# A change to a kernel

A Trainium2 kernel in Tile. Each change is traced through the code before it is run; then its result is given, and at the end why.

## The inputs

From the reference program:

~~~python
D_MODEL = 1024
BATCH = 1
SEQ = 1024
DEPTH = 1
GRID_W = 64
CTX_LEN = 256
HEAD_DIM = 64
N_Q_HEADS = 8
N_KV_HEADS = 2
GROUP = N_Q_HEADS // N_KV_HEADS
WINDOW = 128
BLOCK = 128
ROPE_THETA = 10000.0
N_FOURIER_GROUPS = 4
FOURIER_GROUP_CH = 128
FOURIER_W = N_FOURIER_GROUPS * FOURIER_GROUP_CH
Q_W = N_Q_HEADS * HEAD_DIM
KV_W = N_KV_HEADS * HEAD_DIM
IN_W = Q_W + 2 * KV_W + FOURIER_W + 2 * D_MODEL
D_FF = 2816
CONV_WIDTH = 3
EPS = 1e-6
NEG = -1e30
kernel_name = "hybrid_swa_fnet_convffn_dit_block"
_drawn_inputs = setup_inputs
def setup_inputs(seed: int = 0) -> dict:
    key = jax.random.key(seed)
    ks = jax.random.split(key, 19)
    f32 = jnp.float32
    D = D_MODEL
    def nrm(k, shape, s):
        return jax.random.normal(k, shape, f32) * s
    return {
        'x': nrm(ks[0], (BATCH, SEQ, D), 1.0),
        'c': nrm(ks[1], (BATCH, D), 1.0),
        'ctx': nrm(ks[2], (BATCH, CTX_LEN, D), 1.0),
        'c_ctx': nrm(ks[3], (D,), 1.0),
        'w_mod': nrm(ks[4], (DEPTH, D, 6 * D), 0.5 * D ** -0.5),
        'b_mod': nrm(ks[5], (DEPTH, 6 * D), 0.01),
        'g_pre1': 1.0 + nrm(ks[6], (DEPTH, D), 0.05),
        'g_post1': 1.0 + nrm(ks[7], (DEPTH, D), 0.05),
        'g_pre2': 1.0 + nrm(ks[8], (DEPTH, D), 0.05),
        'g_post2': 1.0 + nrm(ks[9], (DEPTH, D), 0.05),
        'w_in': nrm(ks[10], (DEPTH, D, IN_W), D ** -0.5),
        'sink': nrm(ks[11], (DEPTH, N_Q_HEADS), 0.5),
        'w_pa': nrm(ks[12], (DEPTH, Q_W, D), Q_W ** -0.5),
        'w_pf': nrm(ks[13], (DEPTH, FOURIER_W, D), FOURIER_W ** -0.5),
        'w_out': nrm(ks[14], (DEPTH, D, D), D ** -0.5),
        'w_up': nrm(ks[15], (DEPTH, D, 2 * D_FF), D ** -0.5),
        'conv_w': nrm(ks[16], (DEPTH, CONV_WIDTH, D_FF), CONV_WIDTH ** -0.5),
        'conv_b': nrm(ks[17], (DEPTH, D_FF), 0.01),
        'w_down': nrm(ks[18], (DEPTH, D_FF, D), D_FF ** -0.5),
    }
def setup_inputs(seed=0):
    import zlib
    import numpy as np
    out = dict(_drawn_inputs(seed))
    spreads = {}
    factors = {'b_mod': 3.678,
     'g_pre1': 3.364,
     'g_post1': 3.702,
     'g_pre2': 2.998,
     'g_post2': 3.798,
     'sink': 64.0,
     'conv_b': 28.297}
    for name, (base, spread) in spreads.items():
        noise = np.random.default_rng([zlib.crc32(name.encode()), seed]).standard_normal(out[name].shape)
        drawn = base * np.exp(spread * noise) if base else spread * noise
        out[name] = __import__('jax').numpy.asarray(drawn.astype(out[name].dtype))
    for name, factor in factors.items():
        out[name] = (out[name] * factor).astype(out[name].dtype)
    return out
~~~

## The kernel

This version passes the check below. Parts that the changes do not touch are left out, as marked.

~~~python
import math
from contextlib import ExitStack
import numpy as np
import concourse.bass as bass
import concourse.tile as tile
from concourse import mybir
from concourse._compat import with_exitstack
F = mybir.dt.float32
R = mybir.dt.float32r
AF = mybir.ActivationFunctionType
ALU = mybir.AluOpType
AX = mybir.AxisListType
P = 128
D = 1024
S = 1024
# ... lines 16 to 30 left out
def block_kernel(ctx: ExitStack, tc: tile.TileContext, t: dict, out: bass.AP, dbg: dict):
# ... lines 32 to 48 left out
    store = nc.sync.dma_start
# ... lines 50 to 61 left out
    def mm3(ps, a, b, start, stop):
        (ah, al), (bh, bl) = a, b
        nc.tensor.matmul(ps, ah, bh, start=start, stop=False, skip_group_check=True)
        nc.tensor.matmul(ps, ah, bl, start=False, stop=False, skip_group_check=True)
        nc.tensor.matmul(ps, al, bh, start=False, stop=stop, skip_group_check=True)
# ... lines 67 to 79 left out
    sga_d, sgf_d = dscr("sga_d", [D, S]), dscr("sgf_d", [D, S])
    mf_d = dscr("mf_d", [D, S])
    x1_d = dscr("x1_d", [S, D])
    gt_d = dscr("gt_d", [2, P, D])
# ... lines 84 to 122 left out
    MOV = {"P1": "B11", "P2": "B21", "P3": "B22", "P4": "T4n", "P5": "T1", "P6": "T2", "P7": "T3"}
    OPS = ("B11", "B21", "T2", "T1", "T3", "T4n", "B22")
    def hb_tiles(hp, ops, n, ta="ha", tb="hb"):
# ... lines 126 to 131 left out
    def hb_puts(hb, o, srcs, eng=None):
        for i, ks in ((0, slice(0, 3)), (1, slice(3, 4))):
            for c, src in srcs.items():
                split(*(x[i][:, :, c * P:(c + 1) * P] for x in hb[o]), src.rearrange("p (k n) -> p k n", k=4)[:, ks, :], eng)
    def hb_part(hb, o, cs, k0, k1, eng=None):
        for c, src in cs.items():
            for i, (a, b) in enumerate(((0, 3), (3, 4))):
                a, b = max(a, k0), min(b, k1)
                if a < b:
                    split(*(x[i][:, a - 3 * i:b - 3 * i, c * P:(c + 1) * P] for x in hb[o]),
                          src[:, a * P:b * P].rearrange("p (k n) -> p k n", n=P), eng)
    def moving(hb):
        return {o: [[a[:, 0, :], a[:, 1, :], a[:, 2, :], b[:, 0, :]] for a, b in hb[o]] for o in hb}
# ... lines 145 to 156 left out
    def wino(pairs, items, psf, hooks, slots=False, seng=None):
# ... lines 158 to 211 left out
        def do_mm(j, p, ks=None):
            d, (_, _, nm, hb, nk) = st[j], pairs[j]
# ... lines 214 to 217 left out
            bh, bl = hb[MOV[p]]
# ... lines 219 to 274 left out
        def run2(k0, k1):
            for k in range(k0, k1):
# ... lines 277 to 311 left out
        def main(k):
# ... lines 313 to 315 left out
            after(k)
        def after(k):
            for fn in later.pop(k, ()):
                fn()
            if post.get(k):
                fn = post.pop(k)()
                if fn:
                    later.setdefault(k + 2, []).append(fn)
        def run(k0, k1):
            for k in range(k0, k1):
# ... lines 326 to 330 left out
            if k1 == m:
                after(m)
        def mm(k, ks=None):
            do_mm(*items[k], ks)
        def evac(k, late=False):
            post[k + 1] = do_evac(*items[k])
            if not late:
                after(k)
# ... lines 339 to 342 left out
        return run, lead, main, do_load, do_conv, do_add, mm, evac, after, st
    psA = pool("psA", 1, space=PSUM)
    def ps(name):
        return psA.tile([P, 512], F, tag="ps", name=name, bufs=8)
    for r0 in range(0, VROWS, P):
# ... lines 348 to 350 left out
        pv = ps(f"pv{r0}")
# ... lines 352 to 357 left out
    hb = hb_tiles(hbp, ("B11", "T1"), 4, "ga", "gb")
# ... lines 359 to 366 left out
    hraw = {}
# ... lines 368 to 432 left out
                eng.tensor_scalar(out=o, in0=i, scalar1=a, scalar2=b, op0=ALU.mult, op1=ALU.add)
    def x_turn(tk):
        pt[tk] = transpose8(xs[tk], ps, f"x{tk}")
    pt = {}
    def x_raw(tk):
        hraw[tk, 1] = s(f"hr{tk}1")
        copy(hraw[tk, 1], pt[tk][1])
    def x_first(tk, ks=range(4), kh=0, eng=None):
        if ks[0] == 0:
            hraw[tk, kh] = s(f"hr{tk}{kh}")
        affine(hraw[tk, kh], pt[tk][kh], kh, eng, ks)
    def x_second(tk, ks, eng):
        affine(hraw[tk, 1], hraw[tk, 1], 1, eng, ks)
    modp = {}
    sel0 = misc.tile([P, P], F, name="sel0")
    nc.vector.tensor_scalar_mul(sel0, ones, sel[:, 0:1])
    def mod_rows(q, ks):
        if ks[0] == 0:
            modp[q] = ps(f"mr{q}")
        for k in ks:
            g = k % 4 * 32
            nc.tensor.matmul(modp[q][g:g + 32, :], sv32[:, k, :], wms[q, k], start=k < 4, stop=k >= 4, skip_group_check=True)
    def mod_copy(q):
        rows = s(f"mc{q}")
        nc.vector.tensor_copy(rows, modp[q])
        modp[q] = rows
    def mod_turn(q):
        pm = ps(f"pm{q}")
        for i in range(4):
            nc.tensor.matmul(pm[:, 2 * i:2 * i + 2], modp[q][:, i * P:(i + 1) * P], sel, start=True, stop=True)
        modp[q] = pm
    def mod_vec(q):
        k0, ks = 2 * q, slice(2 * q, 2 * q + 2)
        for c in range(2):
            add(sx[:, c, ks], modp[q][:, c:4:2], vec[:, VSH1 + k0:VSH1 + k0 + 2])
            add(ax[:, c, ks], modp[q][:, 4 + c:8:2], vec[:, VSC1 + k0:VSC1 + k0 + 2])
            nc.vector.scalar_tensor_tensor(out=ax[:, c, ks], in0=ax[:, c, ks], scalar=1.0, in1=vec[:, VG1 + k0:VG1 + k0 + 2],
                                           op0=ALU.add, op1=ALU.mult)
    w_in = t["w_in"]
    ropet = [[misc.tile([P, 512], F, tag=f"rope{i}{h}", name=f"rope{i}{h}") for h in range(2)] for i in range(2)]
    def rope_load():
        for i in range(2):
            for h in range(2):
                load(out=ropet[i][h], in_=t["rope"][i, :, h * 512:(h + 1) * 512])
    SWAP = [(i + 16) % 32 for i in range(32)]
    def w_quads(w, c1, c2):
        def ld(key, q):
            c, kh = (c1, c2)[int(key[1]) - 1], int(key[2]) - 1
            load(out=q.rearrange("p (k c) -> p k c", k=4),
                 in_=w[kh * 512:(kh + 1) * 512, c:c + P].rearrange("(k p) c -> p k c", p=P))
        return ld
    def raw_evac(post, name):
        def ev(q, pst, sn):
            d = s(f"c{q}_{name}")
            if sn is None:
                copy(d, pst)
            else:
                add(d, pst, sn)
            return lambda: post(q // 10 - 1, q % 10 - 1, d)
        return ev
    def rope_split(src, h, name, dst, r):
        sh = s(f"sh{name}")
        nc.vector.stream_shuffle(sh, src, SWAP)
        mul(sh, sh, ropet[1][h], nc.gpsimd)
        mul(src, src, ropet[0][h])
        add(src, src, sh, nc.gpsimd)
        def done():
            hi, lo = s(f"rh{name}", R), s(f"rl{name}", R)
            split(hi, lo, src)
            for d, part in zip(dst, (hi, lo)):
                store(out=d[r:r + P, h * 512:(h + 1) * 512], in_=fbits(part))
        return done
    def post_kv(m, h, d):
        if m == 0:
            return rope_split(d, h, f"k{h}", (kh_d, kl_d), 0)
        store(out=v_d[:, h * 512:(h + 1) * 512], in_=d)
    def post_q(j):
        def post(m, h, d):
            return rope_split(d, h, f"q{j + m}{h}", (qh_d, ql_d), (j + m) * P)
        return post
# ... lines 513 to 519 stand in the diff
        def post(m, h, d):
            ft[j + m, h] = d
        return post
    mov = moving(hb)
    def w_in_pair(c1, c2, post, nm):
        return (w_quads(w_in, c1, c2), raw_evac(post, nm), nm, mov, 4)
    def g_pair(j):
        return w_in_pair(GA0 + j * P, GF0 + j * P, post_g(j), f"g{j}")
    pairs = []
    for j in range(6):
        pairs.append(g_pair(j))
        if j == 2:
            pairs.append(w_in_pair(K0, V0, post_kv, "kv"))
        if j in (2, 4):
            pairs.append(w_in_pair(Q0 + (j - 2) * P, Q0 + (j - 1) * P, post_q(j - 2), f"q{j - 2}"))
    pairs += [w_in_pair(F0 + j * P, F0 + (j + 1) * P, post_f(j), f"f{j}") for j in (0, 2)]
    pairs += [g_pair(j) for j in (6, 7)]
    items = wino_items(len(pairs), START)
    hooks = {}
# ... lines 539 to 554 stand in the diff
            for k in range(4):
                nc.tensor.matmul(pc[:, k:k + 1], rows[:, k * P:(k + 1) * P], sel[:, 0:1], start=True, stop=True)
            ks = slice(h * 4, h * 4 + 4)
            if w == 0:
                add(s2[:, ks], pc[:, :4], vec[:, VSH2 + h * 4:VSH2 + h * 4 + 4])
            else:
# ... lines 561 to 567 stand in the diff
    wmt, rowp = {}, {}
    def ada_load(g, ks, spare=True):
        for k in ks:
            if k < 6 and spare:
                if k % 3 == 0:
                    st_.append(hbp.tile([P, 3, 512], F, tag="ha", name=f"wa{g}{k}", bufs=10))
                wmt[g, k] = st_[-1][:, k % 3, :]
                load(out=wmt[g, k], in_=w_mod[k * P:(k + 1) * P, groups[g][0]:groups[g][0] + 512])
            else:
                wmt[g, k] = wm_load(k, groups[g][0])
    def ada_rows(g, half):
        if half == 0:
            rowp[g] = ps(f"ar{g}")
        for k in range(half * 4, half * 4 + 4):
            o = k % 4 * 32
            nc.tensor.matmul(rowp[g][o:o + 32, :], sv32[:, k, :], wmt[g, k], start=k < 4, stop=k >= 4, skip_group_check=True)
    def ada_copy(g):
# ... lines 585 to 599 stand in the diff
        ss = tiny(f"css{i}", 2, 8)
        for h in range(2):
            load(out=xt[h], in_=t["ctx"][i * P:(i + 1) * P, h * 512:(h + 1) * 512])
            junk = s(f"jc{i}{h}")
            nc.scalar.activation(out=junk, in_=xt[h], func=AF.Square, accum_out=ss[:, h:h + 1])
        r = rstd_of(ss, f"c{i}")
        for h in range(2):
            nc.vector.tensor_scalar_mul(xt[h], xt[h], r)
        cxt[i] = xt
    def ctx_turn(i):
        for kh, pt in enumerate(transpose8(cxt[i], ps, f"c{i}")):
            for k in range(4):
                kk = kh * 4 + k
                if i == 0 and k % 2 == 0:
                    hcr[kk // 2] = s(f"hcr{kk // 2}")
                o = (kk % 2) * L + i * P
                o, a, b = hcr[kk // 2][:, o:o + P], ax[:, 1, kk:kk + 1], sx[:, 1, kk:kk + 1]
                if kh == 0:
                    nc.scalar.activation(out=o, in_=pt[:, k * P:(k + 1) * P], func=AF.Identity, scale=a, bias=b)
                else:
                    nc.vector.tensor_scalar(out=o, in0=pt[:, k * P:(k + 1) * P], scalar1=a, scalar2=b, op0=ALU.mult, op1=ALU.add)
    def ctx_split():
        for j in range(4):
            hc[j] = (s(f"hch{j}", R), s(f"hcl{j}", R))
            split(*hc[j], hcr[j])
    fold = {}
    tu = small.tile([P, 12], F, tag="tu", name="tu")
    tu2 = small.tile([P, 8], F, tag="tu2", name="tu2")
    pt_ = small.tile([P, 16], F, tag="pt_", name="pt_")
    def fold_group(g):
        f0, f1 = ft[g, 0], ft[g, 1]
        for h in range(2):
            for e in range(2):
                o = g * 4 + h * 2 + e
                nc.vector.tensor_reduce(out=pt_[:, o:o + 1], in_=ft[g, h][:, e::2], op=ALU.add, axis=AX.X)
        o = g * 4
        sub(tu[:, g:g + 1], pt_[:, o:o + 1], pt_[:, o + 1:o + 2])
        sub(tu2[:, g:g + 1], pt_[:, o + 2:o + 3], pt_[:, o + 3:o + 4])
        add(tu[:, g:g + 1], tu[:, g:g + 1], tu2[:, g:g + 1])
        fe, fo = s(f"fe{g}"), s(f"fo{g}")
        add(fe[:, 1:], f0[:, 1:], f1[:, :0:-1], nc.gpsimd)
        sub(fo[:, 1:], f0[:, 1:], f1[:, :0:-1], nc.gpsimd)
        nc.vector.tensor_copy(tu[:, 4 + g:5 + g], fe[:, 256:257])
        nc.vector.tensor_copy(tu[:, 8 + g:9 + g], fo[:, 256:257])
        fold[g] = []
        for w, src in enumerate((fe, fo)):
            d = s(f"fd{g}{w}")
            for e, op in enumerate((add, sub) if w == 0 else (sub, add)):
                op(d[:, e * 256 + 1:e * 256 + 256], src[:, 1:256], src[:, 511:256:-1], nc.gpsimd if w else None)
                if w == 0:
                    op(d[:, e * 256:e * 256 + 1], f0[:, 0:1], f1[:, 0:1])
                else:
                    nc.vector.memset(d[:, e * 256:e * 256 + 1], 0.0)
            fold[g].append(d)
    NI = len(items)
    where = {it: k for k, it in enumerate(items)}
    NP = len(pairs)
    for g in range(4):
        at(where[NP - 4 + g // 2, "P3"] + 2 + g % 2, lambda g=g: fold_group(g))
    at(NI - 14, lambda: ctx_norm(0))
    at(NI - 13, lambda: ctx_norm(1))
    at(NI - 10, lambda: ctx_turn(0))
    at(NI - 8, lambda: ctx_turn(1))
    at(NI - 6, ctx_split)
    vT, dtr = [], {}
    def late_loads(i):
        if i == 0:
            c128.append(s("c128"))
            load(out=c128[0][:, :2 * P], in_=t["dftc"])
            alt.append(s("alt"))
            load(out=alt[0], in_=t["alt"].to_broadcast([P, 512]))
        elif i == 1:
            for j in range(4):
                wkv[j] = s(f"wkv{j}")
                load(out=wkv[j].rearrange("p (k c) -> p k c", k=2),
                     in_=w_in[j * 256:(j + 1) * 256, K0:K0 + 256].rearrange("(k p) c -> p k c", p=P))
        elif i == 2:
            for j in range(4):
                wr = wkv[j]
                wkv[j] = (s(f"wkvh{j}", R), s(f"wkvl{j}", R))
# ... lines 680 to 689 left out
    for i, k in enumerate((14, 11)):
        at(NI - k, lambda i=i: late_loads(i))
    run, lead, main, pre, conv, sums, mm, evac, after, st = wino(pairs, items, ps, hooks, seng=nc.vector)
    with tc.manual_schedule():
# ... lines 694 to 711 left out
        hb.update(hb_tiles(hbp, [o for o in OPS if o not in hb], 10))
        mov.update(moving(hb))
# ... lines 714 to 742 left out
        hb_part(hb, "B11", {c: hraw[c, 0] for c in (0, 2, 1, 3)}, 0, 2)
# ... lines 744 to 752 left out
            x_first(tk, (2, 3), 0, alt_(tk))
        mm(1, range(2))
        conv(2, "P1")
        hb_part(hb, "B11", {c: hraw[c, 0] for c in (0, 2, 1, 3)}, 2, 4)
        mm(2, range(2))
        mod_rows(2, range(8))
        ada_load(1, range(KT))
        mm(0, range(2, 4))
        mod_copy(2)
        mod_turn(2)
        mm(1, range(2, 4))
        mod_vec(2)
        engs = (nc.vector, None, None, nc.vector)
        b21 = {c: hraw[c, 1] for c in (0, 1, 3, 2)}
        for c in range(4):
            x_second(c, (0, 1), engs[c])
        mod_rows(3, range(4))
        mm(2, range(2, 4))
        mod_rows(3, range(4, 8))
        ada_load(2, range(KT))
        hb_part(hb, "B21", b21, 0, 2)
        conv(0, "P2")
        mod_copy(3)
        mod_turn(3)
        x_square(4)
        x_square(5)
        mod_vec(3)
        def turn(tk, kh):
            p_ = ps(f"ptx{tk}{kh}")
            for k in range(4):
                nc.tensor.transpose(p_[:, k * P:(k + 1) * P], xs[tk][kh][:, k * P:(k + 1) * P], ident)
            pt.setdefault(tk, {})[kh] = p_
        def t1(c, eng=None):
            sub(hraw[c, 0], hraw[c + 4, 0], hraw[c, 0], eng)
        for c in range(4):
            x_second(c, (2, 3), engs[c])
        hb_part(hb, "B21", b21, 2, 4)
        mm(3)
        x_norm(4)
        for tk in (4, 5):
            x_scale(tk, 0, nc.vector)
        conv(1, "P2")
        x_square(6)
        x_square(7)
        for tk in (4, 5):
            turn(tk, 0)
        conv(2, "P2")
        mm(4)
        x_norm(6)
        for tk in (6, 7):
            x_scale(tk, 0, nc.vector)
        for tk in (4, 5):
            x_first(tk, range(4), 0, alt_(tk))
        ada_rows(0, 0)
        for tk in (6, 7):
            turn(tk, 0)
        for tk in (6, 7):
            x_first(tk, range(4), 0, alt_(tk))
        mm(5)
        ada_rows(0, 1)
        for c in range(4):
            t1(c)
        sums(0, "S1")
        hb_puts(hb, "T1", {c: hraw[c, 0] for c in range(4)})
        conv(0, "P5")
        ada_copy(0)
        ada_load(3, range(KT))
        for tk in range(4, 8):
            x_scale(tk, 1, None)
        ada_rows(1, 0)
        ada_rows(1, 1)
        ada_copy(1)
        ada_load(4, range(KT))
        for tk in (4, 5):
            turn(tk, 1)
        for j in range(3):
            evac(j)
        for j in range(3, 6):
            evac(j, True)
        sums(1, "S1")
# ... lines 833 to 839 stand in the diff
        sums(2, "S1")
        conv(2, "P5")
        for tk in (6, 7):
            x_first(tk, range(4), 1)
        mm(7)
        ada_rows(2, 0)
        for j in range(3):
            sums(j, "S3")
            sums(j, "S2")
# ... lines 849 to 855 stand in the diff
        ada_copy(2)
# ... lines 857 to 883 stand in the diff
            sub(hraw[c, 0], hraw[c, 1], hraw[c, 0])
        for k in range(-12, 12):
# ... lines 886 to 897 stand in the diff
        for k in range(15, 17):
            lead(k)
            mm(k)
            evac(k)
    run(17, NI - 5)
    with tc.manual_schedule():
        lead(NI - 5)
        lead(NI - 4)
        mm(NI - 5)
        evac(NI - 5)
        for i in range(3, 5):
# ... lines 909 to 914 stand in the diff
        for j in range(4):
            wh, wl = wkv[j]
            for k in range(2):
                for m in range(2):
                    o = k * 256 + m * P
                    mm3(pkv[m][:, :L], (wh[:, o:o + P], wl[:, o:o + P]), tuple(x[:, k * L:(k + 1) * L] for x in hc[j]),
                        j == 0 and k == 0, j == 3 and k == 1)
        c128, alt = c128[0], alt[0]
        ptu = ps("ptu")
        nc.tensor.matmul(ptu[:, :8], c128[:, :P], tu[:, :8], start=True, stop=True)
        nc.tensor.matmul(ptu[:, 8:12], c128[:, P:2 * P], tu[:, 8:12], start=True, stop=True)
        mm(NI - 2)
        mm(NI - 1)
        misc.release()
        hbp.release()
        mid = pool("mid", 1, side="right")
        miscA = pool("miscA", 1, side="left")
        def m2(name, dtype=F):
            return mid.tile([P, 512], dtype, tag="m", name=name, bufs=28)
        def mp(name, w, dtype=F):
            return mid.tile([P, 640], dtype, tag="p", name=name, bufs=12)[:, :w]
        def m4(name, dtype=F):
            return mid.tile([P, 1024], dtype, tag="l", name=name, bufs=6)
        dtab = {}
        def dft_table(w):
            for j in range(2):
                if w == 0:
                    hi, lo = m2(f"dth{w}{j}", R), m2(f"dtl{w}{j}", R)
                else:
                    hi, lo = mp(f"dth{w}{j}", 512, R), mp(f"dtl{w}{j}", 512, R)
                split(hi, lo, dtr[w, j])
                dtab[w, j] = (hi, lo)
        kst = []
        for kv in range(NKV):
            kt_ = m4(f"kst{kv}", R)
            load(out=fbits(kt_[0:64, :]), in_=kh_d[kv * 64:(kv + 1) * 64, :])
            load(out=fbits(kt_[64:128, :]), in_=kl_d[kv * 64:(kv + 1) * 64, :])
            kst.append(kt_)
        mask = miscA.tile([P, 1152], F, tag="mask", name="mask")
        load(out=mask, in_=t["mask"])
        snk = miscA.tile([P, NH], F, tag="snk", name="snk")
        load(out=snk, in_=t["sink"].to_broadcast([P, NH]))
        dft_table(0)
        kcs = s("kcs", R)
        split(kcs[:, :L], kcs[:, L:], pkv[0][:, :L])
        vcT = s("vcT")
        copy(vcT[:, :L], pkv[1][:, :L])
        tuo = small.tile([P, 12], F, tag="tuo", name="tuo")
        nc.vector.tensor_copy(tuo, ptu[:, :12])
        kc = m2("kc", R)
        for kv in range(NKV):
            load(out=fbits(kc[0:64, kv * L:(kv + 1) * L]), in_=fbits(kcs[kv * 64:(kv + 1) * 64, :L]))
            load(out=fbits(kc[64:128, kv * L:(kv + 1) * L]), in_=fbits(kcs[kv * 64:(kv + 1) * 64, L:]))
        for j in range(2):
            dtr[1, j] = s(f"dt1{j}")
            load(out=dtr[1, j], in_=t["dft"][1, j * P:(j + 1) * P, :])
        nsnk = miscA.tile([P, NH], F, tag="nsnk", name="nsnk")
        nc.vector.tensor_scalar_mul(nsnk, snk, -1.0)
        after(NI - 2)
# ... lines 974 to 980 stand in the diff
        return psB.tile([P, 512], F, tag=tag, name=name, bufs=bufs)
    vst = {}
    def v_stack(i, src):
        pv = ps1(f"pvs{i}", "pt")
        for k in range(2):
            nc.tensor.transpose(pv[:, k * P:(k + 1) * P], src[:, k * P:(k + 1) * P], ident)
        vt = m2(f"vst{i}", R)
        hi = vt.rearrange("p (b x d) -> p b x d", b=4, x=2)
        pvv = pv[:, :256].rearrange("p (b d) -> p b d", b=4)
        copy(hi[:, :, 0, :], pvv)
        sub(hi[:, :, 1, :], pvv, fbits(hi[:, :, 0, :]))
        vst[2 * i] = (vt, 0)
        vst[2 * i + 1] = (vt, 2 * P)
    four, chan = {}, {}
    def dft_chan(g):
        chan[g] = []
        for w in range(2):
            pa_ = ps1(f"pab{g}{w}", "pt")
            for j in range(4):
                nc.tensor.matmul(pa_[:, j * P:(j + 1) * P], fold[g][w][:, j * P:(j + 1) * P], c128[:, w * P:(w + 1) * P], start=True, stop=True)
            hi, lo = s(f"abh{g}{w}", R), s(f"abl{g}{w}", R)
            split(hi, lo, pa_)
            chan[g].append((hi, lo))
    pqs = {}
    def dft_pos(g, wide=False):
        if wide:
            pp = psB.tile([P, 1024], F, tag="ss", name=f"ppq{g}", bufs=2)
            pq = pqs[g] = [pp[:, :512], pp[:, 512:]]
        else:
            pq = pqs[g] = [ps1(f"ppq{g}{w}") for w in range(2)]
        for w in range(2):
            for e in range(2):
                for j in range(2):
                    c, cs = e * 2 + j, slice(e * 256, e * 256 + 256)
                    mm3(pq[w][:, cs], tuple(x[:, c * P:(c + 1) * P] for x in chan[g][w]), tuple(x[:, cs] for x in dtab[w, j]), j == 0, j == 1)
    def dft_out(g):
        pq = pqs[g]
        tmp = s(f"ftm{g}")
        o0, o1 = s(f"fr0{g}"), s(f"fr1{g}")
        for w, e in ((0, 0), (1, 1)):
            cs = slice(e * 256, e * 256 + 256)
            m = 4 + 4 * w + g
            nc.vector.scalar_tensor_tensor(out=tmp[:, cs], in0=alt[:, :256], scalar=tuo[:, m:m + 1], in1=pq[w][:, cs], op0=ALU.mult, op1=ALU.add)
        sub(o0[:, 0::2], tmp[:, :256], pq[1][:, :256])
        sub(o0[:, 1::2], pq[0][:, 256:], tmp[:, 256:])
        add(o1[:, 510:0:-2], tmp[:, 1:256], pq[1][:, 1:256])
        add(o1[:, 511::-2], pq[0][:, 256:], tmp[:, 256:])
        nc.vector.tensor_copy(o1[:, 0:1], tuo[:, g:g + 1])
        for h, o in ((0, o0), (1, o1)):
            four[g, h] = (s(f"fh{g}{h}", R), s(f"fl{g}{h}", R))
            split(*four[g, h], o, None if g == 3 else nc.gpsimd)
    aT = {(kv, h): m4(f"aT{kv}{h}") for kv in range(NKV) for h in range(2)}
    def att_load(b, kv):
        nm = f"{b}{kv}"
        qs = []
        for i, src in enumerate((qh_d, ql_d)):
            q_ = miscA.tile([P, 512], R, tag="q", name=f"qs{nm}{i}", bufs=6)
            for half in range(2):
                load(out=fbits(q_[half * 64:half * 64 + 64, :]).rearrange("p (g q) -> p g q", g=GRP),
                     in_=src[kv * 256:(kv + 1) * 256, b * P:(b + 1) * P].rearrange("(g d) q -> d g q", d=HD))
            qs.append(q_)
        return qs
    class Unit:
        def __init__(self, b, kv):
            self.b, self.kv, self.nm = b, kv, f"{b}{kv}"
            self.k0, self.k1 = max(0, b - 1), min(NT, b + 2)
            self.nl = (self.k1 - self.k0) * P
            self.w = self.nl + L
            mo = P if b == 0 else 0
            self.mk = mask[:, 640:640 + self.w] if b == NT - 1 else mask[:, mo:mo + self.w]
            self.tiles = list(range(self.k0, self.k1)) + [8, 9]
            self.qs = att_load(b, kv)
            self.pt, self.parts = {}, {}
        def score(self, g):
            lo = 512 - self.nl
            if g == 0:
                self.mx = tiny(f"mx{self.nm}", 4, 16)
            ssc = psB.tile([P, 1024], F, tag="ss", name=f"ss{self.nm}{g}", bufs=2)
            for i in range(2):
                nc.tensor.matmul(ssc[:, lo:512], self.qs[i][:, g * P:(g + 1) * P], kst[self.kv][:, self.k0 * P:self.k1 * P], start=i == 0, stop=i == 1)
# ... lines 1061 to 1115 left out
    def pf_load(i):
        j, h = divmod(i, 2)
        if j < KT:
# ... lines 1119 to 1121 left out
            load(out=pfs[i], in_=sgf_d[j * P:(j + 1) * P, h * 512:(h + 1) * 512])
# ... lines 1123 to 1126 left out
    def pf_tile(i, ks):
# ... lines 1128 to 1133 left out
        if ks[-1] == 3:
            mul(pfs[i], pfp[i], pfs[i])
            store(out=mf_d[j * P:(j + 1) * P, h * 512:(h + 1) * 512], in_=pfs[i])
# ... lines 1137 to 1170 left out
    def pa_load(j, h, alloc):
        pal[j, h] = (alloc(f"sga{j}{h}"), alloc(f"mf{j}{h}"))
        for x, src in zip(pal[j, h], (sga_d, mf_d)):
# ... lines 1174 to 1267 left out
    def ps(name):
        return psC.tile([P, 512], F, tag="ps", name=name, bufs=8)
# ... lines 1270 to 1278 left out
    def wo_load(k, h):
        raw = s(f"wor{k}{h}")
        load(out=raw, in_=t["w_out"][k * P:(k + 1) * P, h * 512:(h + 1) * 512])
        if h == 0:
            if k == 0:
                w0 = [hbl.tile([P, 3, 512], R, tag="ha", name=f"w0a{i}", bufs=4)[:, j, :] for i in range(4) for j in range(3)]
                w0s.extend(w0 + [hbl.tile([P, 1, 512], R, tag="hb", name=f"w0b{i}", bufs=4)[:, 0, :] for i in range(4)])
# ... lines 1286 to 1289 left out
    for i, (j, h) in enumerate(PA):
        if i % 2 == 0 and 4 <= i // 2 + 4 < KT:
            paw[i // 2 + 4] = merge_w(t["w_pa"], i // 2 + 4, "pa")
        if i >= EARLY:
            pa_tile(j, h, ps(f"pa{j}{h}"))
# ... lines 1295 to 1298 left out
    for h in range(2):
        load(out=G1[h], in_=gt_d[0, :, h * 512:(h + 1) * 512])
    def y_mm(tk, h, ks=range(KT)):
        if ks[0] == 0:
            yp[tk] = ps(f"y{tk}{h}")
# ... lines 1304 to 1312 left out
    def x1_store(tk):
        for h in range(2):
            store(out=x1_d[tk * P:(tk + 1) * P, h * 512:(h + 1) * 512], in_=xr[tk][h])
# ... lines 1316 to 1345 left out
    def y_turn(tk):
        pt[tk] = transpose8([zn[tk, h] for h in range(2)], ps, f"z{tk}")
# ... lines 1348 to 1366 left out
    CH = [(0, HF % 3)] + [(c, 3) for c in range(HF % 3, HF, 3)]
# ... lines 1368 to 1373 left out
    def g_store(f, p, *parts):
        c, k = place[f % HF]
        for d, x in zip(g_d[c, p], parts):
            store(out=d[:, :, k * P:(k + 1) * P].rearrange("m p t -> p m t"), in_=x.rearrange("p (m t) -> p m t", t=P))
# ... lines 1378 to 1428 left out
    def d_load(c, kh, n):
        k0, nk = CH[c]
        res = []
        for k in range(nk):
            raw = s(f"wd{c}{kh}{n}{k}")
            r = (kh * HF + k0 + k) * P
# ... lines 1435 to 1437 left out
    def d_place(c, o):
        slot = (c * 7 + OPS.index(o)) % 9
        parts = []
        for i in range(2):
# ... lines 1442 to 1445 left out
            else:
                hp, n = (hbl, 4) if slot == 7 and i == 0 else (hbp, 10)
                parts.append([hp.tile([P, 1, 512], R, tag="hb", name=f"d{o}{c}{i}{k}", bufs=n)[:, 0, :] for k in range(3)])
        dmov[c][o] = parts
    def d_prep(c, jl):
# ... lines 1451 to 1464 left out
        def split_at(i, o, n, k):
            at(i, lambda: put(o, n, k))
            at(i + 1, lambda: put_low(o, n, k))
        first = c == 0
        for i, a in zip((-4, -2, -1, 0, 2) if first else (-10, -8, -7, -5, 1),
                        (("11", 0, 0), ("21", 1, 0), ("12", 0, 1), ("22", 1, 1), ("21b", 1, 0))):
            at(i0 + i, lambda a=a: ld(*a))
        for k in range(nk):
# ... lines 1473 to 1475 left out
            at(i0 + e + k, lambda k=k: diff("11", "12", "11", k, nc.gpsimd))
            at(i0 + e + 1 + k, lambda k=k: diff("T2", "22", "11", k))
            at(i0 + e + 2 + k, lambda k=k: diff("12", "22", "12", k, nc.gpsimd))
            split_at(i0 + (5 if first else 2) + k, "T2", "T2", k)
            split_at(i0 + (7, 5)[not first] + k, "T1", "11", k)
            at(i0 + 6 + k, lambda k=k: diff("T2", "21b", "T2", k, nc.gpsimd))
            split_at(i0 + (9, 8)[not first] + k, "T3", "12", k)
            split_at(i0 + 11 + k, "T4n", "T2", k)
# ... lines 1484 to 1498 left out
    def d_store(i, n):
        store(out=out[i * P:(i + 1) * P, n * 512:(n + 1) * 512], in_=yd[i, n])
# ... lines 1501 to 1542 left out
    hb = hb_tiles(hbl, ("B11", "B21"), 4)
    mov = moving(hb)
# ... lines 1545 to 1559 left out
    def load_g2():
        for h in range(2):
            G2.append(s(f"G2{h}"))
            load(out=G2[h], in_=gt_d[1, :, h * 512:(h + 1) * 512])
    at(pos[NF - 1, "P3"] + 6, swap_misc)
    at(pos[NF + 12, "P1"], load_g2)
    run, ahead, flush, due, pre, conv, sums, mm, evac, st = wino(pairs, items, ps, hooks, True)
    with tc.manual_schedule():
        for tk in range(NT):
# ... lines 1569 to 1598 left out
            if 3 <= tk:
                hb_puts(hb, "B11", {tk - 3: h2[tk - 3, 0]})
                hb_puts(hb, "B21", {tk - 3: h2[tk - 3, 1]}, nc.gpsimd)
# ... lines 1602 to 1607 left out
        hb.update(hb_tiles(hbp, OPS[2:], 10))
        mov.update(moving(hb))
# ... lines 1610 to 1638 left out
        hb_puts(hb, "T1", {0: h2[0, 0], 1: h2[1, 0]})
# ... lines 1640 to 1646 left out
        hb_puts(hb, "T1", {2: h2[2, 0], 3: h2[3, 0]})
# ... lines 1648 to 1670 left out
        hb_puts(hb, "T2", {c: h2[c, 0] for c in range(4)})
# ... lines 1672 to 1680 left out
        hb_puts(hb, "T3", {c: h2[c + 4, 0] for c in range(4)})
# ... lines 1682 to 1691 left out
        hb_puts(hb, "T4n", {c: h2[c, 0] for c in range(4)})
        hb_puts(hb, "B22", {c: h2[c + 4, 1] for c in range(4)})
# ... lines 1694 to 1763 left out
def _arrays(a):
# ... lines 1765 to 1769 left out
    rows = np.stack([b[2], a["g_post1"].reshape(D), b[5], a["g_post2"].reshape(D)])
    out = {
# ... lines 1772 to 1774 left out
        "w_down": a["w_down"].reshape(FF, D), "vecs": vecs, "rows": rows,
# ... lines 1776 to 1789 left out
~~~

## The check

Each version is built for the chip and then run in the instruction-level simulator with its race detector on. The run must end, and the outputs must be finite and agree with the reference within bounds. A version can fail by a data race, a semaphore race, a deadlock, NaN or inf, wrong values, a read of memory that it has not written, or a refusal by the build. The simulator fills memory that was never written with NaN and refuses most reads of bytes that still belong to an earlier tile. Tile gives a tile its slot at its first write; tiles of one tag take their slots in the order in which the code first writes them, while other ready work may be reordered; a deadlock over slots is found when the kernel is built. The race detector takes semaphore waits and drains, with what follows from them, as order. Queue order serves between TensorE's matmuls and transposes, except in the row-tile case below; on another engine it does not order a compute instruction's write after an earlier compute instruction's read, whatever the distance. It also counts as data races, when nothing orders them, two engines on one PSUM bank and 32-partition quadrant, reads included; two matmuls from different row tiles of one tiling mode into one bank and quadrant; and two Pool instructions in which different Q7 cores both read or both write the same 16 partitions, the cores being counted from each operand's start partition. A wait on an engine's compute instruction covers its earlier compute instructions. Most reads of SBUF or PSUM bytes last written under another tensor's name are refused, padding included.

## Change 1, to the kernel above

~~~diff
--- before.py
+++ after.py
@@ -513,7 +513,7 @@
     def post_g(j):
         def post(m, h, d):
             nc.scalar.activation(out=d, in_=d, func=AF.Sigmoid)
-            store(out=(sga_d, sgf_d)[m][j * P:(j + 1) * P, h * 512:(h + 1) * 512], in_=d)
+            return lambda: store(out=(sga_d, sgf_d)[m][j * P:(j + 1) * P, h * 512:(h + 1) * 512], in_=d) and None
         return post
     ft = {}
     def post_f(j):
@@ -539,16 +539,21 @@
     def at(k, *fns):
         hooks.setdefault(k, []).extend(fns)
     def gate_rows(i, h):
-        def done(rows):
-            pg = ps(f"pg{i}{h}")
-            nc.tensor.matmul(pg, sel0, rows, start=True, stop=True)
+        def fetch():
             bt, gp = s(f"bt{i}{h}"), s(f"gp{i}{h}")
             load(out=bt, in_=t["rows"][2 * i:2 * i + 1, h * 512:(h + 1) * 512].to_broadcast([P, 512]))
             load(out=gp, in_=t["rows"][2 * i + 1:2 * i + 2, h * 512:(h + 1) * 512].to_broadcast([P, 512]))
+            gtr[i, h] = bt, gp
+        def done(rows):
+            bt, gp = gtr[i, h]
+            pg = ps(f"pg{i}{h}")
+            nc.tensor.matmul(pg, sel0, rows, start=True, stop=True)
             add(bt, pg, bt)
             mul(bt, bt, gp)
-            store(out=gt_d[i, :, h * 512:(h + 1) * 512], in_=bt)
-        return done
+        def keep():
+            store(out=gt_d[i, :, h * 512:(h + 1) * 512], in_=gtr[i, h][0])
+        return fetch, done, keep
+    gtr = {}
     def col_vec(w, h):
         def done(rows):
             pc = ps(f"pc{w}{h}")
@@ -561,7 +566,7 @@
                 add(a2[:, ks], pc[:, :4], vec[:, VSC2 + h * 4:VSC2 + h * 4 + 4])
                 nc.vector.scalar_tensor_tensor(out=a2[:, ks], in0=a2[:, ks], scalar=1.0, in1=vec[:, VG2 + h * 4:VG2 + h * 4 + 4],
                                                op0=ALU.add, op1=ALU.mult)
-        return done
+        return None, done, None
     groups = [((c0 * 2 + h) * 512, done) for c0, f in ((2, lambda h: gate_rows(0, h)), (3, lambda h: col_vec(0, h)),
                                                        (4, lambda h: col_vec(1, h)), (5, lambda h: gate_rows(1, h)))
               for h, done in ((h, f(h)) for h in range(2))]
@@ -585,15 +590,21 @@
         rows = s(f"ac{g}")
         copy(rows, rowp[g])
         rowp[g] = rows
-    def ada_done(g):
-        groups[g][1](rowp[g])
+    def ada_done(k, g):
+        fetch, done, keep = groups[g][1]
+        if fetch:
+            at(k, fetch)
+            at(k + 6, keep)
+        at(k + 3, lambda: done(rowp[g]))
+    for g in range(6):
+        ada_done(17 + 2 * g, g)
     for g in (6, 7):
-        k0 = 20 + (g - 6) * 10
+        k0 = 28 + (g - 6) * 10
         for k in range(KT):
             at(k0 + k, lambda g=g, k=k: ada_load(g, (k,), False))
         at(k0 + 8, lambda g=g: ada_rows(g, 0))
         at(k0 + 12, lambda g=g: (ada_rows(g, 1), ada_copy(g)))
-        at(k0 + 15, lambda g=g: ada_done(g))
+        ada_done(k0 + 13, g)
     hcr, hc, cxt, wkv = {}, {}, {}, {}
     def ctx_norm(i):
         xt = [s(f"cx{i}{h}") for h in range(2)]
@@ -833,7 +844,6 @@
         conv(1, "P5")
         for tk in (4, 5):
             x_first(tk, range(4), 1)
-        ada_done(0)
         mm(6)
         for tk in (6, 7):
             turn(tk, 1)
@@ -849,7 +859,6 @@
         conv(0, "P6")
         mm(8)
         ada_rows(2, 1)
-        ada_done(1)
         for c in range(4):
             sub(hraw[c, 0], hraw[c + 4, 1], hraw[c, 0])
         hb_puts(hb, "T2", {c: hraw[c, 0] for c in range(4)})
@@ -857,27 +866,24 @@
         ada_load(5, range(KT))
         ada_rows(3, 0)
         ada_rows(3, 1)
-        ada_done(2)
-        ada_copy(3)
         conv(1, "P6")
         conv(2, "P6")
+        ada_copy(3)
         mm(9)
         ada_rows(4, 0)
-        ada_done(3)
-        for j in range(4, 7):
+        for j in range(4, 9):
             after(j)
         evac(9)
         for c in range(4):
             sub(hraw[c + 4, 0], hraw[c + 4, 1], hraw[c + 4, 0])
         mm(10)
         ada_rows(4, 1)
-        ada_copy(4)
         hb_puts(hb, "T3", {c: hraw[c + 4, 0] for c in range(4)})
         mm(11)
         ada_rows(5, 0)
-        ada_done(4)
         for j in range(3):
             conv(j, "P7")
+        ada_copy(4)
         evac(10)
         evac(11)
         for c in range(4):
@@ -886,12 +892,11 @@
             lead(k)
         mm(12)
         ada_rows(5, 1)
-        ada_copy(5)
+        hb_puts(hb, "T4n", {c: hraw[c, 0] for c in range(4)})
         mm(13)
         mm(14)
-        ada_done(5)
-        hb_puts(hb, "T4n", {c: hraw[c, 0] for c in range(4)})
         hb_puts(hb, "B22", {c: hraw[c + 4, 1] for c in range(4)})
+        ada_copy(5)
         for k in range(12, 15):
             lead(k)
             evac(k)
@@ -909,6 +914,7 @@
             late_loads(i)
         late_loads(2)
         mm(NI - 4)
+        after(NI - 4)
         mm(NI - 3)
         evac(NI - 3)
         pkv = [ps(f"pkv{m}") for m in range(2)]
@@ -974,7 +980,8 @@
         evac(NI - 2)
         after(NI - 1)
         evac(NI - 1)
-        after(NI)
+        for k in range(NI, NI + 3):
+            after(k)
         psA.release()
     psB = pool("psB", 1, space=PSUM)
     def ps1(name, tag="ps", bufs=2):
~~~

### Trace

**Step 1. The hunks.**
- `post_g`: the sigmoid stays. The store of `d` to `sga_d`/`sgf_d` becomes a returned lambda.
- `gate_rows`: split into `fetch` (loads `bt`, `gp`), `done` (matmul into `pg`, add, mul) and `keep` (store to `gt_d`), joined through `gtr`.
- `col_vec`: returns `None, done, None`.
- `ada_done(k, g)`: registers hooks at `k`, `k+3`, `k+6`. Groups 0-5 use `17 + 2*g`; `k0` for groups 6 and 7 moves from 20/30 to 28/38, with done registered from `k0 + 13`.
- Manual section: the direct `ada_done(0..5)` calls go. `ada_copy(3)`, `(4)`, `(5)` move later, `T4n` puts move earlier, and `range(4, 7)` becomes `range(4, 9)`.
- End: `after(NI - 4)` is added, and `after(NI)` becomes `NI..NI+2`.

**Step 2. Does the returned store reach the machine?** `raw_evac` returns `lambda: post(...)`. `after` runs `fn = post.pop(k)()`, and a truthy result goes to `later[k + 2]`, which `after(k + 2)` runs. The lambda yields `None` through `and None`, and that loop ignores results anyway. `rope_split` already uses this path with `done`. The loop values `m`, `h`, `d`, `j` are function arguments, so each lambda holds its own tile.

**Step 3. First trips of `later`.** `evac(0..2)` sets `post[1..3]`, and `evac(3..5, True)` sets `post[4..6]`. The loop over 4, 5, 6 pops those three into `later[6]`, `later[7]`, `later[8]`. With the old `range(4, 7)`, entries 7 and 8 would be lost; `range(4, 9)` runs 6, 7 and 8. `evac(9)` then calls `after(9)`, and `evac(10)`, `evac(11)` and the loops over 12-14 and 15-16 follow. Could `post[3]` be dropped? No printed line calls `after(3)` in either version, and the kernel before would then have lost that output too. `do_evac` is not printed; items 0-2 are P1 alone, which finishes no quadrant by itself.

**Step 4. Last trips.** `evac(NI-5)` calls `after(NI-5)`. A store queued by `after(NI-6)` sits at `later[NI-4]`, run by the new `after(NI - 4)`. One queued at `NI-5` runs inside `evac(NI-3)`. A store queued by `after(NI-3)` or `after(NI-2)` lands at `NI-1` or `NI`; one queued by `after(NI-1)` lands at `NI+1`; one queued by `after(NI)` lands at `NI+2`. The `after(NI - 1)` already there and the new `range(NI, NI + 3)` cover all of these. No store is lost, so `sga_d` and `sgf_d` are fully written before `pf_load` and `pa_load` read them. These are tracked by Tile through the DRAM tensors.

**Step 5. Hook indices.** `pairs` holds 6 g, 1 kv, 2 q, 2 f and 2 g: 13 pairs, or 91 items at seven products each.
- g=0: fetch 17, done 20, keep 23.
- g=1: fetch 19, done 22, keep 25.
- g=5: done at 30.
- g=6: loads 28-35, rows at 36 and 40, copy at 40, fetch 41, done 44, keep 47.
- g=7: loads 38-45, rows 46 and 50, fetch 51, done 54, keep 57.

All are below `NI - 6 = 85`, where the passing code still has the hook `ctx_split`. Is 17 too early to be run? `run(17, NI - 5)` begins there. The line that calls hooks is left out, so index 17 cannot be checked in text; it is the first index that `run` covers. `gtr[i, h]` is set at `k`, read at `k+3` and `k+6`, so no KeyError arises.

**Step 6. Names and values.** `groups` order is gate h0, h1; col_vec for c0=3 and c0=4; then gate for c0=5. Thus 0, 1, 6, 7 have `fetch`, and 2-5 skip it under `if fetch`. `lambda: done(rowp[g])` closes over function locals, and `rowp[g]` has been replaced by the SBUF copy: `ada_copy(5)` comes before item 17, and the hook copies at 40 and 50 precede 44 and 54. `pg` is read by VectorE with `bt` as the one SBUF tensor, as before. `sel0`, `vec`, `a2` and `s2` are persistent.

**Step 7. PSUM, eight `ps` banks.** Moved copies keep `ar3`, `ar4`, `ar5` longer. A cautious count at `ada_rows(5, 0)` assumes P5 of three pairs still open (items 6-8 have no evac), a bank for each of P6's items 9, 10 and 11, `ar4` and `ar5`: 8. At `ada_copy(5)`: three P5, items 12, 13, 14, and `ar5`: 7. Both fit, and the removed `pc`/`pg` banks give room. The allocations inside `do_mm` are not printed, so this rests on that assumption. Each bank belongs to one tile, so Tile keeps engines apart.

**Step 8. `T4n` puts moved before `mm(13)`.** The `ha` tag has 10 slots: five operands beyond `B11`/`T1` take two each, and the `wa{g}` tiles share them. Could the puts need a slot whose reader comes later? The last reader of `wa5` tiles is `ada_rows(5, 1)` (k=4, 5), written just before the puts. `hraw[c, 0]` is finished by the `sub(hraw[c, 0], hraw[c, 1], hraw[c, 0])` above. `T4n` still precedes `B22`, so the order of first writes is the same. Neither `mm(13)` nor `mm(14)`, which are P7 on `T3`, waits on `T4n`.

**Step 9. SBUF slots of `s`.** The count `bufs` is left out. `ac0..ac5` now live to items 20-30, up to six at once, while early `bt`/`gp` pairs disappear from the crowded first section. By item 17 the sixteen `hraw` tiles have had their last puts, which frees more than six. Deadlock near the end? A store delayed from `NI-6` comes after `late_loads(2)`, which allocates eight `wkvh`/`wkvl` tiles, so one or two more slots are held there. A wait for such a slot by an earlier-written instruction on the store's own engine, or by one that the store waits for, would be a cycle in a manual schedule. Nothing printed shows the pool full at that place, so this stays open as the main risk.

**Step 10. Races.** No semaphore is written by hand, and no new Pool instruction or row-tile matmul appears: `ada_rows` keeps its operands and output quadrants unchanged. The store in `keep` reads `bt` after `mul`, a dependency Tile orders. `gt_d` is read only for `G1` and `G2`, well after item 57.

**Step 11. Weighing.** Every delayed callback has an `after` that reaches it, every moved read follows its writer, and the bank and `ha` counts fit. The riskiest new access is the deferred store of the last gate tiles, closed for completeness by `for k in range(NI, NI + 3)`. The remaining danger is a build-time slot deadlock from tiles held longer. A pass is the forecast.

Verdict before the run: it passes the check (chance of passing: 75 in 100).

### Result

The version passed the check. It also gave the right result on a Trainium2 chip.

## Why change 1 passed

A near version produced NaN or inf:

~~~text
NonfiniteError: sgf_d_79 has 65536 nan elements, 100%
~~~

From that version to this one:

~~~diff
--- before.py
+++ after.py
@@ -915,4 +915,5 @@
         late_loads(2)
         mm(NI - 4)
+        after(NI - 4)
         mm(NI - 3)
         evac(NI - 3)
@@ -980,5 +981,6 @@
         after(NI - 1)
         evac(NI - 1)
-        after(NI)
+        for k in range(NI, NI + 3):
+            after(k)
         psA.release()
     psB = pool("psB", 1, space=PSUM)
~~~

The most fragile point is the deferred store. `post_g` used to issue `store(...)` at once. It now returns a lambda that `after` queues with `later.setdefault(k + 2, []).append(fn)`, so the block of `sga_d` or `sgf_d` is written only if `after(k + 2)` is called. The code itself decides the case: a callback in `later` runs only through a matching `after`.

At the tail, `after(NI-6)` queues for `NI-4`, for which no `evac` is printed; the new `after(NI - 4)` runs it. Callbacks queued by `after(NI-1)` and `after(NI)` land at `NI+1` and `NI+2`; `for k in range(NI, NI + 3)` reaches both. Earlier, `range(4, 9)` picks up `later[7]` and `later[8]`.

The near version lacked `after(NI - 4)` and stopped at `after(NI)`. Its message reports 65536 NaN elements, which is 128 × 512, exactly one `[j * P:(j + 1) * P, h * 512:(h + 1) * 512]` block: a read, likely by `pf_load`, of an `sgf_d` block whose store was never issued. The message does not say which block, nor which of the two repairs would have saved it; each alone was not run. In the kernel before the change, the direct store inside `post` needed no later call.

The trace in hindsight. The forecast was right. Step 4 decided it: it followed each queued store to `NI-4`, `NI+1` and `NI+2` and found the added call for each; step 3 did the same for entries 7 and 8. Step 7's bank counts rested on unprinted allocations in `do_mm`, step 5's index 17 on the unprinted body of `run`, and step 3's remark on items 0-2 on the unprinted `do_evac`. The pass settles step 9's open doubt about a slot deadlock and the question whether the hook at 17 is run, since `done` would otherwise stop the build with a KeyError on `gtr[0, 0]`.

To carry over. When a store is turned into a callback that a later step must run, list every index at which one can be queued, the last ones and any skipped by the schedule included, and find the call that runs each.
